# A change to a kernel

A Trainium2 kernel in Tile for eight cores. Each change is traced through the code before it is run; then its result is given, and at the end why.

## The inputs

From the reference program:

~~~python
D_MODEL = 1024
BATCH = 1
SEQ = 512
DEPTH = 1
CHUNK = 64
CONV_WIDTH = 31
CONV_DIM = D_MODEL
RWKV_DIM = D_MODEL
RWKV_HEAD = 64
RWKV_HEADS = RWKV_DIM // RWKV_HEAD
DECAY_LORA = 64
AAA_LORA = 64
GATE_LORA = 128
D_FF = 4 * D_MODEL
N_BRANCH = 2
RMS_EPS = 1e-6
LN_EPS = 1e-5
GN_EPS = 64e-5
RWKV_COLS = 3 * RWKV_DIM + DECAY_LORA + AAA_LORA + GATE_LORA
IN_COLS = 2 * CONV_DIM + RWKV_COLS + N_BRANCH * D_MODEL
kernel_name = 'hybrid_conformer_rwkv7_adaln_block'
_first_inputs = setup_float32
_narrow_inputs = setup_float32
~~~

The reference program's inputs, by name, type and shape, before any split over the cores:

~~~text
x: bfloat16 [1, 512, 1024]
c: bfloat16 [1, 1024]
w_ada: bfloat16 [1, 1024, 6144]
b_ada: bfloat16 [1, 6144]
g_norm1: bfloat16 [1, 1024]
w_in: bfloat16 [1, 1024, 7424]
conv_w: bfloat16 [1, 31, 1024]
conv_b: bfloat16 [1, 1024]
conv_ln_g: bfloat16 [1, 1024]
conv_ln_b: bfloat16 [1, 1024]
w_conv_pw: bfloat16 [1, 1024, 1024]
b_conv_pw: bfloat16 [1, 1024]
rwkv_mix: bfloat16 [1, 3328]
rwkv_w0: bfloat16 [1, 1024]
rwkv_w2: bfloat16 [1, 64, 1024]
rwkv_a0: bfloat16 [1, 1024]
rwkv_a2: bfloat16 [1, 64, 1024]
rwkv_g2: bfloat16 [1, 128, 1024]
rwkv_k_k: bfloat16 [1, 1024]
rwkv_k_a: bfloat16 [1, 1024]
rwkv_r_k: bfloat16 [1, 16, 64]
rwkv_gn_g: bfloat16 [1, 1024]
rwkv_gn_b: bfloat16 [1, 1024]
w_rwkv_o: bfloat16 [1, 1024, 1024]
w_out: bfloat16 [1, 1024, 1024]
g_norm2: bfloat16 [1, 1024]
w_ff1: bfloat16 [1, 1024, 4096]
w_ff2: bfloat16 [1, 4096, 1024]
g_final: bfloat16 [1024]
~~~

## The kernel

This version passes the check below. Parts that the changes do not touch are left out, as marked.

~~~python
import contextlib
import math
import numpy as np
import ml_dtypes
from concourse import mybir
import concourse.bass as bass
from concourse.libnrt import PhysicalAddress, get_dma_mask_from_physical, logical_to_physical_core_id
BF = mybir.dt.bfloat16
F32 = mybir.dt.float32
ACT = mybir.ActivationFunctionType
ALU = mybir.AluOpType
GROUPS = [list(range(8))]
A_DEC = math.exp(-0.5)
def input_shard_spec():
    ax = ("core_a", "core_b", "hbm")
    return {
        "conv_w": (None, None, ax),
        "conv_b": (None, ax),
        "rwkv_w0": (None, ax),
        "rwkv_w2": (None, None, ax),
        "rwkv_a0": (None, ax),
        "rwkv_a2": (None, None, ax),
        "rwkv_g2": (None, None, ax),
        "rwkv_k_k": (None, ax),
        "rwkv_k_a": (None, ax),
        "rwkv_r_k": (None, ax, None),
        "rwkv_gn_g": (None, ax),
        "rwkv_gn_b": (None, ax),
        "w_ff1": (None, None, ax),
        "w_ff2": (None, ax, None),
    }
def _consts():
    p = np.arange(128)[:, None]
    f64 = np.arange(64)[None, :]
    pp = p % 64
    su = (pp < f64).astype(np.float32)
    incl = (pp <= f64).astype(np.float32)
    sl = (pp > f64).astype(np.float32)
    b16 = (pp // 16 == f64 // 16).astype(np.float32)
    b32 = (pp // 32 == f64 // 32).astype(np.float32)
    f128 = np.arange(128)[None, :]
    ident = (p == f128).astype(np.float32)
    bo = (p // 64 == f128 // 64).astype(np.float32)
    tau = np.arange(65)[None, :]
    cu = (pp < tau).astype(np.float32) - (pp < 32).astype(np.float32)
    cum2 = np.concatenate([cu * (p // 64 == q) for q in range(2)], 1)
    parts = {
        "ident": ident,
        "bo": bo,
        "cen": ident - bo / 64.0,
        "sel": (p // 64 == np.arange(2)[None, :]).astype(np.float32),
        "sel64": (p // 64 == np.arange(2)[None, :]).astype(np.float32) / 64.0,
        "quadsum": (p % 32 == f128 % 32).astype(np.float32),
        "cum": cum2,
        "su": su,
        "incl": incl,
        "mDT": su * b16,
        "mE32T": su * b32 * (1 - b16),
        "mE64T": su * (1 - b32),
        "mD": sl * b16,
        "i64": (pp == f64).astype(np.float32),
    }
    off, cols, arrs = {}, 0, []
    for k, v in parts.items():
        off[k] = (cols, v.shape[1])
        cols += v.shape[1]
        arrs.append(v)
    return off, np.concatenate(arrs, 1).astype(ml_dtypes.bfloat16)
def kernel(tc, ins, outs):
    E = mybir.EngineType
    with tc.sbuf_pool(name="sb", bufs=1) as sb, tc.psum_pool(name="ps", bufs=1) as psp:
        stages = _body(tc, ins, outs, sb, psp)
        full, base = {E.PE, E.SP, E.Activation, E.DVE}, {E.PE, E.SP}
        anchors = []
        for engines in (full, full, full, full, full, {E.Pool, E.DVE, E.SP, E.Activation}):
            with contextlib.ExitStack() as es:
                if engines:
                    es.enter_context(tc.manual_schedule(engines=engines))
                for i in anchors:
                    es.enter_context(tc.issue_after(i.ins))
                anchors = next(stages, None) or []
def _body(tc, ins, outs, sb, psp):
    from concourse.kernels.custom_comms import mesh
    nc = tc.nc
    ins = {k: v[:] for k, v in ins.items()}
    out = outs[0]
    off, carr = _consts()
    cdram = nc.inline_tensor(carr, name="kconsts")
    V, S, G, PE, SP = nc.vector, nc.scalar, nc.gpsimd, nc.tensor, nc.sync
    SYNC = mybir.DependencyInfo(mybir.DependencyClass.Sync, mybir.DependencyReason.DATA)
    I32 = mybir.dt.int32
    cnt = [0]
    def T(shape, dt=BF, name=None, tag=None, bufs=None):
        if tag is None:
            return sb.tile(shape, dt, name=name)
        return sb.tile(shape, dt, name=name, tag=tag, bufs=bufs or 1)
    def P(tag, shape, dt=F32, bufs=None):
        cnt[0] += 1
        return psp.tile(shape, dt, tag=tag, name=f"{tag}{cnt[0]}", bufs=bufs)
    def PA(shape, dt=F32):
        return P("A", shape, dt, bufs=3)
    def PB(shape, dt=F32):
        return P("B", shape, dt, bufs=5)
    def gate(dma, after):
        tc.add_manual_dep(dma.ins, after.ins.name, SYNC, reason="gate")
        return dma
    RK = 0.375 ** 0.5
    def rsq(va, y, t):
        for _ in rsq_steps(va, y, t):
            pass
    def rsq_steps(va, y, t, yo=None):
        V.tensor_scalar(y.bitcast(I32), va.bitcast(I32), -0.5, 1594420397.0, ALU.mult, ALU.add)
        yield
        V.tensor_tensor(t, y, y, ALU.mult)
        yield
        V.tensor_tensor(t, t, va, ALU.mult)
        yield
        V.scalar_tensor_tensor(t, t, -2.0431732493, t, ALU.add, ALU.mult)
        yield
        V.scalar_tensor_tensor(y if yo is None else yo, t, 1.8761839244, y, ALU.add, ALU.mult)
        yield
    x_t = T([128, 4, 1024], BF, "x_t", "s_x")
    def ldx(eng, a):
        eng.dma_start(out=x_t[:, a, :], in_=ins["x"][0][a * 128:(a + 1) * 128, :])
    crow = T([8, 128], BF, "crow")
    idt = T([128, 128], BF, "idt")
    K = T([128, carr.shape[1]], BF, "K")
    wrm = T([128, 1], F32, "wrm")
    V.memset(wrm[:], 0.0)
    S.activation(wrm[:], wrm[:], ACT.Exp)
    ldx(SP, 0)
    SP.dma_start(out=crow[:], in_=ins["c"][0].rearrange("(r f) -> r f", f=128))
    SP.dma_start(out=idt[:], in_=cdram[:, 0:128])
    ldx(SP, 2)
    ldx(S, 1)
    ldx(S, 3)
    pidS = SP.partition_id()
    xo = T([128, 1024], BF, "xo")
    SP.dma_start(out=xo[0:64, :], in_=ins["x"][0][bass.ds(pidS * 64, 64), :])
    ada1 = T([128, 8, 256], BF, "ada1", "s_ada1")
    SP.dma_start(out=ada1[:], in_=ins["w_ada"][0][:, bass.ds(pidS * 256, 256)].rearrange("(k p) c -> p k c", p=128))
    wt = {}
    t = T([128, 8, 256], BF, "w_lora", "s_lora")
    SP.dma_start(out=t[:], in_=ins["w_in"][0][:, 5120:5376].rearrange("(k p) c -> p k c", p=128))
    wt["wa"], wt["g"] = t[:, :, 0:128], t[:, :, 128:256]
    ident = idt[:]
    def C(name, n=None):
        o, w = off[name]
        v = K[:, o:o + w]
        if n is not None:
            v = v.unsqueeze(1).to_broadcast([128, n, w])
        return v
    ones = T([128, 512], BF, "ones")
    V.memset(ones[:], 1.0)
    R1 = T([12, 128], BF, "R1")
    SP.dma_start(out=R1[0:3, :], in_=ins["rwkv_mix"][0, 0:3072].rearrange("(r f) -> r f", f=1024)[:, bass.ds(pidS * 128, 128)])
    SP.dma_start(out=R1[3:5, :], in_=ins["rwkv_mix"][0, 3072:3328].rearrange("(r f) -> r f", f=128))
    w2a2 = T([128, 128], BF, "w2a2")
    SP.dma_start(out=w2a2[0:64, :], in_=ins["rwkv_w2"][0])
    SP.dma_start(out=w2a2[64:128, :], in_=ins["rwkv_a2"][0])
    R2 = T([96, 128], BF, "R2")
    Rc = T([32, 128], BF, "Rc")
    V.memset(Rc[:], 0.0)
    V.memset(xo[64:128, :], 0.0)
    R3 = T([128, 128], BF, "R3")
    V.memset(R3[:], 0.0)
    cw = ins["conv_w"][0]
    g2 = T([128, 128], BF, "g2")
    G.dma_start(out=R2[0:48, :], in_=ins["b_ada"][0].rearrange("(r f) -> r f", f=128))
    G.dma_start(out=R2[48:56, :], in_=ins["g_norm1"][0].rearrange("(r f) -> r f", f=128))
    w0r = T([64, 128], BF, "w0r")
    V.memset(w0r[:], 0.0)
    for i, nm in enumerate(["rwkv_a0", "rwkv_k_k", "rwkv_k_a"]):
        G.dma_start(out=R1[5 + i:6 + i, :], in_=ins[nm])
    G.dma_start(out=w0r[0:1, :], in_=ins["rwkv_w0"])
    G.dma_start(out=R1[8:9, :], in_=ins["rwkv_r_k"].rearrange("a h j -> a (h j)"))
    G.dma_start(out=R1[9:10, :], in_=ins["rwkv_gn_g"])
    G.dma_start(out=R1[10:11, :], in_=ins["rwkv_gn_b"])
    G.dma_start(out=R1[11:12, :], in_=ins["conv_b"])
    ss1 = T([128, 5], F32, "ss1")
    V.memset(ss1[:], 1024.0)
    sqd = T([128, 2, 1024], BF, "sqd", "s_dg")
    def sq_act(a):
        S.activation(sqd[:, 0, :], x_t[:, a, :], ACT.Square, accum_out=ss1[:, a:a + 1])
    sq_act(0)
    sq_act(3)
    V.scalar_tensor_tensor(sqd[:, 1, :], x_t[:, 1, :], 1.0, x_t[:, 1, :], ALU.mult, ALU.mult, accum_out=ss1[:, 1:2])
    pc = PA([128, 8], BF)
    PE.transpose(pc[:], crow[:], idt[0:8, 0:8])
    ccol = T([128, 8], F32, "ccol")
    ce = T([128, 8], F32, "ce")
    sc = T([128, 8], BF, "sc")
    V.tensor_copy(ccol[:], pc[:])
    V.tensor_scalar(ce[:], ccol[:], -1.0, 80.0, ALU.mult, ALU.min)
    S.activation(ce[:], ce[:], ACT.Exp)
    V.tensor_scalar(ce[:], ce[:], 1.0, None, ALU.add)
    V.reciprocal(ce[:], ce[:])
    V.scalar_tensor_tensor(sqd[0:64, 1, :], xo[0:64, :], 1.0, xo[0:64, :], ALU.mult, ALU.mult, accum_out=ss1[0:64, 4:5])
    V.tensor_tensor(sc[:], ccol[:], ce[:], ALU.mult)
    sq_act(2)
    S.dma_start(out=Rc[0:15, :].rearrange("j (two c) -> j two c", two=2), in_=cw[0:30, 0:64].rearrange("(j two) c -> j two c", two=2))
    S.dma_start(out=Rc[15:16, 0:64], in_=cw[30:31, 0:64])
    S.dma_start(out=Rc[16:31, 64:128], in_=cw[0:30, 64:128].rearrange("(j two) c -> j two c", two=2)[:, 0, :])
    S.dma_start(out=Rc[16:31, 0:64], in_=cw[0:30, 64:128].rearrange("(j two) c -> j two c", two=2)[:, 1, :])
    S.dma_start(out=Rc[31:32, 64:128], in_=cw[30:31, 64:128])
    va1 = T([128, 5], F32, "va1")
    rs1 = T([128, 5], F32, "rs1")
    tn1 = T([128, 5], F32, "tn1")
    V.tensor_scalar(va1[:], ss1[:], RK / 1024, RK * 1e-6, ALU.mult, ALU.add)
    rsq(va1[:], rs1[:], tn1[:])
    def warm(n):
        pw = PB([128, 512])
        for _ in range(n):
            PE.matmul(pw[:], lhsT=ones[:, 0:128], rhs=ones[:], start=True, stop=True)
    warm(7)
    pm = PA([128, 2])
    for q in range(2):
        for k in range(8):
            PE.matmul(pm[:, q:q + 1], lhsT=ada1[:, k, q * 128:(q + 1) * 128], rhs=sc[:, k:k + 1], start=k == 0, stop=k == 7)
    mod1 = T([128, 2], F32, "mod1")
    i_mod1 = V.tensor_copy(mod1[:], pm[:])
    mg1 = T([128, 8, 2], F32, "mg1")
    mesh.tile_mesh_allgather_device(tc, mg1[:], mod1[:], "R p f -> S p R f", replica_groups=GROUPS)
    p2 = PA([128, 56], BF)
    PE.transpose(p2[:], R2[0:56, :], idt[0:56, 0:56])
    warm(2)
    col2 = T([128, 96], F32, "col2")
    wgrp = [T([128, 4, 8, 128], BF, f"wg{i}", f"s_w{i}") for i in range(2)]
    wslot = {"k": (0, 0), "r": (0, 1), "v": (0, 2), "za": (0, 3), "zb": (1, 0), "gc": (1, 1), "gr": (1, 2)}
    def load_w(name, off_c):
        g_, i_ = wslot[name]
        t = wgrp[g_][:, i_]
        src = ins["w_in"][0][:, bass.ds(pidS * 128 + off_c, 128)]
        wt[name] = t
        return SP.dma_start(out=t, in_=src.rearrange("(k p) c -> p k c", p=128))
    gate(load_w("k", 3072), i_mod1)
    dgr = T([128, 4, 128], BF, "dgr")
    dgo = T([64, 64], BF, "dgo")
    V.tensor_scalar(dgo[:], idt[0:64, 0:64], rs1[0:64, 4:5], None, ALU.mult)
    for a in range(4):
        V.tensor_scalar(dgr[:, a, :], ident, rs1[:, a:a + 1], None, ALU.mult)
    V.tensor_copy(col2[:, 0:56], p2[:])
    pho = [PA([128, 4, 64]) for _ in range(2)]
    for k in range(8):
        PE.matmul(pho[k // 4][:, k % 4, :], lhsT=xo[0:64, k * 128:(k + 1) * 128], rhs=dgo[:], start=True, stop=True)
    pxs = {}
    def trx(k):
        pxs[k] = PB([128, 512])
        for a in range(4):
            PE.matmul(pxs[k][:, a * 128:(a + 1) * 128], lhsT=x_t[:, a, k * 128:(k + 1) * 128], rhs=dgr[:, a, :], start=True, stop=True)
    trx(0)
    p1 = PA([128, 12], BF)
    PE.transpose(p1[:], R1[:], idt[0:12, 0:12])
# ... lines 254 to 261 left out
    ho = T([128, 8, 64], BF, "ho", "b14")
    def mod_evac(e, dst, src, k):
        if e:
            S.activation(dst, src, ACT.Identity, bias=md[:, k:k + 1], scale=s1[:, k:k + 1])
        else:
            V.tensor_scalar(dst, src, s1[:, k:k + 1], md[:, k:k + 1], ALU.mult, ALU.add)
    for k in range(8):
        mod_evac(k // 4, ho[:, k, :], pho[k // 4][:, k % 4, :], k)
# ... lines 270 to 274 left out
    KORD = list(range(8))
    def hev(k):
        mod_evac(k % 2 or k == 6, hT[:, k, :], pxs[k][:], k)
# ... lines 278 to 287 left out
    lall = T([128, 2, 8, 64], BF, "lall", "s_l")
    mesh.tile_mesh_allgather_device(tc, lall[:], lo[:], "R p a f -> S p a R f", replica_groups=GROUPS, stream="l")
    for k in range(2, 8):
        if k < 5:
# ... lines 292 to 299 left out
    gate(load_w("r", 2048), i_lo)
    SP.dma_start(out=K[:], in_=cdram[:])
    SP.dma_start(out=g2[:], in_=ins["rwkv_g2"][0])
    for nm, o_ in (("zb", 1024), ("za", 0), ("v", 4096), ("gc", 5376), ("gr", 6400)):
        i_ld = gate(load_w(nm, o_), i_lo)
# ... lines 305 to 310 left out
    def fill(n):
        while n > 0 and queue:
            kind, f = queue.pop(0)
            f()
            if kind:
                n -= kind
    def drain():
        while queue and queue[0][0] == 0:
            queue.pop(0)[1]()
    def need(key):
        while key not in st:
            assert queue, key
            kind, f = queue.pop(0)
            f()
    def pmm(p, name, k):
        kk = KORD[k]
        PE.matmul(p[:], lhsT=wt[name][:, kk, :], rhs=hT[:, kk, :], start=k == 0, stop=k == 7)
    def proj(name, alloc=PB):
        p = alloc([128, 512])
        for k in range(8):
            pmm(p, name, k)
        return p
    def sm_a(name, p, u):
        S.activation(u[:], p[:], ACT.Copy, scale=omix[name])
    def sm_b(name, p, u):
        V.scalar_tensor_tensor(u[:, 1:512], p[:, 0:511], mixc[name], u[:, 1:512], ALU.mult, ALU.add)
    def shift_mix(name, p):
        u = T([128, 512], BF, "u_" + name, {"wa": "b10", "g": "b11"}.get(name))
        sm_a(name, p, u)
        sm_b(name, p, u)
        return u
    st = {}
    def q_proj(name):
        def mk(k):
            def f():
                if k == 0:
                    st["p" + name] = PA([128, 512])
                pmm(st["p" + name], name, k)
            return f
        for k in range(8):
            queue.append((1, mk(k)))
    def q_op(f):
        queue.append((0, f))
# ... lines 354 to 356 left out
    def o_sma(nm, u):
        def f():
            sm_a(nm, st["p" + nm], u)
            st["u_" + nm] = 1
        return f
    def o_tz():
        S.activation(tz[:], st["pzb"][:], ACT.Tanh, scale=0.5)
# ... lines 364 to 409 left out
    Em = T([128, 8, 64], BF, "Em")
    nh_ = [slice(0, 4), slice(4, 8)]
    for i in range(2):
        S.activation(Ep[:, nh_[i], :], pcc[i][:], ACT.Exp, scale=-A_DEC)
        S.activation(Em[:, nh_[i], :], pcc[i][:, :, 1:65], ACT.Exp, scale=A_DEC)
    def tok_bcast(p, src, blocks):
        for b in blocks:
            for h in range(2):
                PE.matmul(p[h * 64:h * 64 + 64, (b - blocks[0]) * 128:(b - blocks[0] + 1) * 128], lhsT=src[:, b, h:h + 1].to_broadcast([128, 64]), rhs=ident, start=True, stop=True)
# ... lines 419 to 421 left out
    AR = T([128, 2, 8, 64], BF, "AR")
    def c3(t_):
        return t_[:].rearrange("p (n t) -> p n t", t=64)
# ... lines 425 to 447 left out
    for i, nm in enumerate(["g_norm2", "conv_ln_g", "conv_ln_b", "b_conv_pw"]):
        SP.dma_start(out=R3[8 * i:8 + 8 * i, :], in_=ins[nm][0].rearrange("(r f) -> r f", f=128))
    SP.dma_start(out=R3[32:40, :], in_=ins["g_final"].rearrange("(r f) -> r f", f=128))
    hist = [i_ld]
    def paced(dma):
        if len(hist) >= 3:
            gate(dma, hist[-3])
        hist.append(dma)
# ... lines 456 to 459 left out
    def load_big(nm):
        t = T([128, 8, 1024], BF, nm, "s_pw" if nm == "w_conv_pw" else None)
        for q_ in range(3 if nm == "w_out" else 4):
            paced(SP.dma_start(out=t[:, q_ * 2:q_ * 2 + 2, :], in_=ins[nm][0][q_ * 256:(q_ + 1) * 256, :].rearrange("(k p) c -> p k c", p=128)))
        big[nm] = t
    load_big("w_conv_pw")
    ada2 = T([128, 8, 512], BF, "ada2", "s_ada2")
    for q_ in range(2):
        paced(SP.dma_start(out=ada2[:, q_ * 4:q_ * 4 + 4, :], in_=ins["w_ada"][0][q_ * 512:(q_ + 1) * 512, bass.ds(pidS * 512 + 2048, 512)].rearrange("(k p) c -> p k c", p=128)))
    load_big("w_rwkv_o")
    load_big("w_out")
    def blk(n):
        return n // 2, (n % 2) * 64
    RA = [PB([128, 4, 64]) for h in range(2)]
    Lp = [PB([128, 4, 64]) for h in range(2)]
    HS = [slice(0, 64), slice(64, 128)]
    def hn(f):
        for n in range(8):
            b, o = blk(n)
            for h in range(2):
                f(h, n, b, o, HS[h])
# ... lines 481 to 493 left out
    for nm, lst in (("mE32T", ET32), ("mE64T", ET64)):
        for h in range(2):
            t = T([128, 4, 64], BF, f"{nm}{h}")
            G.tensor_tensor(t[:], Lr[h][:], C(nm, 4), ALU.mult)
            lst.append(t)
    def smm(dst, l, r, eye=None, add=None):
        for b in range(4):
            for o in (0, 64):
                if add is not None:
                    PE.matmul(dst[o:o + 64, b, :], lhsT=i64t[o:o + 64, :], rhs=add[o:o + 64, b, :], start=True, stop=False)
                    PE.matmul(dst[o:o + 64, b, :], lhsT=l[o:o + 64, b, :], rhs=r[o:o + 64, b, :], start=False, stop=True)
                    continue
                if eye is not None:
                    PE.matmul(dst[o:o + 64, b, :], lhsT=eye[o:o + 64, b, :], rhs=i64t[o:o + 64, :], start=True, stop=False)
                PE.matmul(dst[o:o + 64, b, :], lhsT=l[o:o + 64, b, :], rhs=r[o:o + 64, b, :], start=eye is None, stop=True)
    def evac(e, dst, src):
        return V.tensor_copy(dst, src) if e == 0 else S.copy(dst, src)
    step = [0]
    def hop(copies, adds, between=None, bal=False, split=False):
        step[0] += 1
        res, pend = [], []
        for h in range(2):
# ... lines 516 to 521 left out
            if as_:
                pa2 = PB([128, len(as_), 4, 64])
                for j, (l, r, z) in enumerate(as_):
                    smm(pa2[:, j], l, r, add=z if split and h else None)
            out_ = []
            if cs:
                t = T([128, len(cs), 4, 64], BF, f"ic{step[0]}_{h}", f"ic{h}", 3)
                evac(h if bal else 1, t[:], pc_[:])
                out_ += [t[:, j] for j in range(len(cs))]
            if as_:
# ... lines 532 to 542 left out
    AV = T([128, 4, 2, 128], BF, "AV")
# ... lines 544 to 550 left out
    def aux_AV():
        pt = PB([128, 4, 128], BF)
        for b in range(4):
            PE.transpose(pt[:, b, :], AR[:, 0, 2 * b:2 * b + 2, :].rearrange("p a t -> p (a t)"), ident)
        S.copy(AV[:, :, :, 0:64], pt[:].rearrange("p b (h j) -> p b h j", h=2))
    def aux_T(dst, src):
        pt = PB([128, 4, 128], BF)
        for b in range(4):
            PE.transpose(pt[:, b, :], src[:, b * 128:(b + 1) * 128], ident)
        S.copy(dst[:], pt[:])
    def aux_vT():
        pt = PB([128, 4, 128])
        for b in range(4):
            PE.matmul(pt[:, b, :], lhsT=u_v[:, b * 128:(b + 1) * 128], rhs=C("cen"), start=True, stop=True)
        S.copy(vT[:], pt[:])
    def aux_KM():
        ts = [PB([128, 4, 128]) for h in range(2)]
        hn(lambda h, n, b, o, hs: PE.matmul(ts[h][o:o + 64, b, :], lhsT=kh[hs, n * 64:n * 64 + 64], rhs=AR[hs, :, n, :], start=True, stop=True))
        mk = K[:, off["su"][0]:off["su"][0] + 128].unsqueeze(1).to_broadcast([128, 4, 128])
        for h in range(2):
            KM[h] = T([128, 4, 128], BF, f"KM{h}")
        V.tensor_tensor(KM[0][:], ts[0][:], mk, ALU.mult)
        S.copy(KM[1][:], ts[1][:])
        for c0, c1 in ((0, 64), (64, 128)):
            G.tensor_tensor(KM[1][:, :, c0:c1], KM[1][:, :, c0:c1], mk[:, :, c0:c1], ALU.mult)
    def aux_LM():
        ts = [PB([128, 4, 64]) for h in range(2)]
        hn(lambda h, n, b, o, hs: PE.matmul(ts[h][o:o + 64, b, :], lhsT=bh[hs, n * 64:n * 64 + 64], rhs=AR[hs, 1, n, :], start=True, stop=True))
        for h in range(2):
            LMr[h] = T([128, 4, 64], BF, f"LM{h}")
            V.tensor_tensor(LMr[h][:], ts[h][:], C("incl", 4), ALU.mult)
    def aux_pl():
        pl = PB([128, 4, 2, 64])
        for h in range(2):
            for n in range(8):
                b, o = blk(n)
                PE.matmul(pl[o:o + 64, b, h, :], lhsT=KM[h][o:o + 64, b, 0:64], rhs=vT[o:o + 64, b, h * 64:h * 64 + 64], start=True, stop=True)
        V.tensor_copy(AV[:, 0:2, :, 64:128], pl[:, 0:2])
        S.copy(AV[:, 2:4, :, 64:128], pl[:, 2:4])
    Zp = [T([128, 544], BF, f"zp{i}") for i in range(2)]
    for i in range(2):
        lo, hi = (0, 64) if i == 0 else (64, 0)
        G.memset(Zp[i][lo:lo + 64, 0:30], 0.0)
        G.memset(Zp[i][lo:lo + 64, 542:544], 0.0)
# ... lines 595 to 600 left out
    def o_zc0():
        V.tensor_scalar(tz[:], tz[:], 0.5, 0.5, ALU.mult, ALU.add)
        V.tensor_tensor(Zp[0][0:64, 30:542], st["pza"][0:64, :], tz[0:64, :], ALU.mult)
    def o_zc1():
        V.tensor_tensor(Zp[1][64:128, 30:542], st["pza"][64:128, :], tz[64:128, :], ALU.mult)
    def o_zs():
        V.tensor_copy(Zp[0][64:128, 0:542], Zp[0][0:64, 1:543])
        S.copy(Zp[1][0:64, 0:542], Zp[1][64:128, 1:543])
    def q_conv(j0, j1):
        def mk(j):
            def f():
                if j == 0:
                    st["pcv"] = PA([128, 512])
                for i in range(2):
                    PE.matmul(st["pcv"][i * 64:i * 64 + 64, :], lhsT=dg[:, i, j, :], rhs=Zp[i][:, 2 * j:2 * j + 512], start=j == 0, stop=j == 15)
            return f
        for j in range(j0, j1):
            queue.append((1, mk(j)))
    def o_cv():
        st["snz"] = S.activation(snz, st["pcv"][:].rearrange("p (d t) -> p d t", t=64), ACT.Identity, bias=c_cb)
        mesh.tile_mesh_alltoall_device(tc, rcz, snz, replica_groups=GROUPS, stream="z")
        gate(SP.dma_start(out=big["w_out"][:, 6:8, :], in_=ins["w_out"][0][768:1024, :].rearrange("(k p) c -> p k c", p=128)), st["snz"])
        st["z"] = 1
    tts = {}
    def o_gate(i, nm):
        def f():
            tt = T([128, 512], BF, "t_" + nm)
            S.activation(tt[:], st["p" + nm][:], ACT.Tanh, scale=0.5)
            tts[nm] = tt
        return f
    def o_gate2(i, nm):
        def f():
            st["sng"] = V.tensor_scalar(sng[:, :, i, :], tts[nm][:].rearrange("p (d t) -> p d t", t=64), 0.5, 0.5, ALU.mult, ALU.add)
            if i == 1:
                mesh.tile_mesh_alltoall_device(tc, rcg.rearrange("p r a t -> p r (a t)"), sng.rearrange("p r a t -> p r (a t)"), replica_groups=GROUPS, stream="g")
        return f
    u_g = T([128, 512], BF, "u_g", "b11")
# ... lines 638 to 644 left out
    def o_g1():
        G.tensor_scalar(u_g[:], g_raw, omix["g"], None, ALU.mult)
        V.scalar_tensor_tensor(u_g[:, 1:512], g_raw[:, 0:511], mixc["g"], u_g[:, 1:512], ALU.mult, ALU.add)
    def o_g2():
        S.activation(tg[:], u_g[:], ACT.Tanh, scale=0.5)
        G.tensor_scalar(tg[:], tg[:], 0.5, 0.5, ALU.mult, ALU.add)
    def o_g3():
        st["pgg"] = PA([128, 512])
        PE.matmul(st["pgg"][:], lhsT=g2[:], rhs=tg[:], start=True, stop=True)
        st["pbn"] = PA([128, 512])
        PE.matmul(st["pbn"][:], lhsT=brk[:], rhs=rk[:], start=True, stop=True)
    def o_g4():
        S.copy(gg[:], st["pgg"][:])
        S.activation(G1[:], st["pgg"][:], ACT.Copy, scale=gng)
        st["G1"] = 1
    def o_g5():
        S.copy(bon[:], st["pbn"][:])
        G.tensor_tensor(bon[:], bon[:], u_v[:], ALU.mult)
    def o_g6():
        S.activation(bon[:], bon[:], ACT.Identity, bias=gnb)
        G.tensor_tensor(B2[:], bon[:], gg[:], ALU.mult)
        st["B2"] = 1
    mod2 = T([128, 4], F32, "mod2")
    mg2 = T([128, 8, 4], F32, "mg2")
    def mod2_mm(q0, q1):
        pm2 = PB([128, q1 - q0])
        for q_ in range(q0, q1):
            for k in range(8):
                PE.matmul(pm2[:, q_ - q0:q_ - q0 + 1], lhsT=ada2[:, k, q_ * 128:(q_ + 1) * 128], rhs=sc[:, k:k + 1], start=k == 0, stop=k == 7)
        S.copy(mod2[:, q0:q1], pm2[:])
        if q1 == 4:
            mesh.tile_mesh_allgather_device(tc, mg2[:], mod2[:], "R p f -> S p R f", replica_groups=GROUPS, stream="m")
    colb = T([128, 24], BF, "colb")
    def o_p3():
        p3 = PA([128, 40])
        PE.matmul(p3[:], lhsT=R3[:], rhs=ident[:, 0:40], start=True, stop=True)
        S.copy(col2[:, 56:96], p3[:])
        S.copy(colb[:], p3[:, 8:32])
    xT = T([128, 8, 64], BF, "xT", "b1")
    def o_xT():
        pxo = PA([128, 8, 64])
        for k in range(8):
            PE.matmul(pxo[:, k, :], lhsT=xo[:, k * 128:(k + 1) * 128], rhs=ident[:, 0:64], start=True, stop=True)
        S.copy(xT[:], pxo[:])
# ... lines 689 to 697 left out
    def btw(n, *fs):
        def f():
            fill(n)
            for g_ in fs:
                g_()
        return f
    def zadd():
        for h in range(2):
            t = T([128, 4, 64], BF, f"Z1{h}")
            V.tensor_tensor(t[:], DT[h][:], C("i64", 4), ALU.add)
            Z.append(t)
    def u_rb():
        sm_b("r", st["pr"], u_r)
# ... lines 711 to 729 left out
    ZF = [zf[h][0] for h in range(2)]
    WU = []
# ... lines 732 to 743 left out
    Q = T([128, 8, 64], BF, "Q")
    Y1 = T([128, 8, 64], F32, "Y1")
    def pairs(f):
        for b in range(4):
            for par in range(2):
                for h in range(2):
                    f(par, slice(par * 64, par * 64 + 64), b, h, HS[h])
    tg_, th_ = [None, None], [None, None]
    for lst, par in ((tg_, 1), (th_, 1), (th_, 0), (tg_, 0)):
        lst[par] = PB([128, 4, 64])
    cht = PB([128, 8, 64])
    def gmm(par, os, b, h, hh):
        PE.matmul(tg_[par][hh, b, :], lhsT=WU[h][os, b, 0:64], rhs=bT[os, b, hh], start=True, stop=False)
        PE.matmul(tg_[par][hh, b, :], lhsT=i64t[os, :], rhs=i64t[os, :], start=False, stop=True)
    def hmm(par, os, b, h, hh):
        PE.matmul(th_[par][hh, b, :], lhsT=bT[os, b, hh], rhs=WU[h][os, b, 64:128], start=True, stop=False)
        PE.matmul(th_[par][hh, b, :], lhsT=kT[os, b, hh], rhs=vT[os, b, hh], start=False, stop=True)
    pairs(gmm)
    pairs(hmm)
    def hs_ev(par):
        return V.tensor_tensor(Hs[:, par::2, :], th_[par][:], dd[:, par::2].unsqueeze(2).to_broadcast([128, 4, 64]), ALU.mult)
    def gm_ev(par):
        for h in range(2):
            i_ = S.copy(Gm[par][HS[h], :, h, :], tg_[par][HS[h]])
        return i_
# ... lines 769 to 785 left out
    def gn_a(n0, n1, pv, b0):
        cs = slice(n0 * 64, n1 * 64)
        w = (n1 - n0) * 64
        pY = PB([128, w])
        for n in range(n0, n1):
            for h in range(2):
                hh = slice(h * 64, h * 64 + 64)
                PE.matmul(pY[hh, (n - n0) * 64:(n - n0) * 64 + 64], lhsT=St[hh, n, :], rhs=Q[hh, n, :], start=True, stop=True)
        V.tensor_tensor(d_[:, cs], pY[:], Y1f[:, cs], ALU.add)
        S.activation(dsq[:, cs], d_[:, cs], ACT.Square)
        def fin_():
            for b in range(n0 // 2, n1 // 2):
                PE.matmul(pv[:, b - b0, :], lhsT=dsq[:, b * 128:(b + 1) * 128], rhs=C("sel64"), start=True, stop=True)
        return fin_
    def gn_b(b0, b1, pv):
        s_ = slice(b0, b1)
        V.tensor_scalar(gv[:, s_], pv[:], RK, RK * 64e-5, ALU.mult, ALU.add)
        yield
        yield from rsq_steps(gv[:, s_], gy[:, s_], gt[:, s_], gb[:, s_])
    def gn_m(n0, n1):
        need("G1")
        cs = slice(n0 * 64, n1 * 64)
        V.tensor_tensor(dgm[:, cs], d_[:, cs], G1[:, cs], ALU.mult)
    def tokproj(w, act, o0, o1):
        p = PA([128, o1 - o0, 64])
        for o in range(o0, o1):
            for k in range(8):
                st["i_tp"] = PE.matmul(p[:, o - o0, :], lhsT=w[:, k, o * 128:(o + 1) * 128], rhs=act[:, k, :], start=k == 0, stop=k == 7)
        return p
    gps = {}
    def gn_bc(n0, n1):
        gps[n0] = PB([128, (n1 - n0) * 64])
        tok_bcast(gps[n0], gb, range(n0 // 2, n1 // 2))
    def gn_mul(n0, n1):
        cs = slice(n0 * 64, n1 * 64)
        V.tensor_tensor(dgm[:, cs], gps[n0][:], dgm[:, cs], ALU.mult)
    def gn_add(n0, n1):
        need("B2")
        cs = slice(n0 * 64, n1 * 64)
        return V.tensor_tensor(y2[:, cs], dgm[:, cs], B2[:, cs], ALU.add)
    def bc8(col, n=8):
        return col.unsqueeze(2).to_broadcast([128, n, 64])
    def bct(row, n=8):
        return row.unsqueeze(1).to_broadcast([128, n, 64])
# ... lines 830 to 833 left out
    def ln_a():
        need("z")
        pmn = PA([128, 64])
        for k in range(8):
            PE.matmul(pmn[:], lhsT=ones[:, 0:128], rhs=rcz[:, k, :], start=k == 0, stop=k == 7)
        st["mu"] = V.tensor_scalar(mu[:], pmn[:], 1.0 / 1024, None, ALU.mult)
        for q in (slice(0, 4), slice(4, 8)):
            G.tensor_tensor(dz[:, q], rcz[:, q], bct(mu[:], 4), ALU.subtract)
            S.activation(dzs[:, q], dz[:, q], ACT.Square)
    def ln_d():
        G.tensor_tensor(hzb[:, 0], dz[:], bc8(colb[:, 0:8]), ALU.mult)
# ... lines 845 to 849 left out
    def ln_b1():
        pvr = PB([128, 64])
        for k in range(8):
            PE.matmul(pvr[:], lhsT=ones[:, 0:128], rhs=dzs[:, k, :], start=k == 0, stop=k == 7)
        st["pvr"] = pvr
    def ln_b2():
# ... lines 856 to 858 left out
        xn, hz, tz2 = hzb[:, 0], hzb[:, 1], hzb[:, 2]
        hq = [slice(0, 4), slice(4, 8)]
        def ma(q):
            V.tensor_tensor(hz[:, q], xn[:, q], bct(yrb[:], 4), ALU.mult)
            if q.start == 0:
                yield
            V.tensor_tensor(hz[:, q], hz[:, q], bc8(colb[:, q.start + 8:q.stop + 8], 4), ALU.add)
            S.activation(tz2[:, q], hz[:, q], ACT.Tanh, scale=0.5)
# ... lines 867 to 872 left out
    def qmm(par, os, b, h, hh):
        PE.matmul(tq[par][hh, b, :], lhsT=WU[h][os, b, 0:64], rhs=LMr[h][os, b, :], start=True, stop=True)
# ... lines 875 to 877 left out
    def chain(n, split=False):
        if split:
            for h in range(2):
                PE.matmul(cht[HS[h], n, :], lhsT=Gm[n % 2][:, n // 2, h, :], rhs=St[:, n, :], start=True, stop=True)
        else:
            PE.matmul(cht[:, n, :], lhsT=Gm[n % 2][:, n // 2].rearrange("p h j -> p (h j)"), rhs=St[:, n, :], start=True, stop=True)
        return V.scalar_tensor_tensor(St[:, n + 1, :], cht[:, n, :], dd[:, n:n + 1], Hs[:, n, :], ALU.mult, ALU.add)
    def q_ev(par):
        V.tensor_tensor(Q[:, par::2, :], tq[par][:], AR[:, 1, par::2, :], ALU.add)
# ... lines 887 to 889 left out
    def ymm(par, os, b, h, hh):
        PE.matmul(ty[par][hh, b, :], lhsT=WU[h][os, b, 64:128], rhs=LMr[h][os, b, :], start=True, stop=False)
        PE.matmul(ty[par][hh, b, :], lhsT=vT[os, b, hh], rhs=KM[h][os, b, 64:128], start=False, stop=True)
# ... lines 893 to 950 left out
    next(lb)
    mesh.tile_mesh_alltoall_device(tc, y2r[:], y2s[:], replica_groups=GROUPS, stream="y")
    next(lb)
    next(lb)
    fill(100)
    mod2_mm(2, 4)
    o_gate2(0, "gc")()
    next(lb)
    next(lb)
    next(lb)
    o_gate2(1, "gr")()
    po = [tokproj(big["w_rwkv_o"], y2r, 4 * hf, 4 * hf + 4) for hf in range(2)]
    yc = T([128, 8, 64], BF, "yc")
    mt = T([128, 8, 64], BF, "mt", "b3")
    for i_zs in lb:
        pass
    for hf in range(2):
        os_ = slice(4 * hf, 4 * hf + 4)
        G.tensor_tensor(yc[:, os_], rcg[:, os_, 0, :], bc8(colb[:, 16 + 4 * hf:20 + 4 * hf], 4), ALU.mult)
        i_mt = V.tensor_tensor(mt[:, os_], po[hf][:], rcg[:, os_, 1, :], ALU.mult)
    G.tensor_tensor(md[:, 16:48], mg2[:].rearrange("p a b -> p (a b)"), col2[:, 16:48], ALU.add)
    gate1 = md[:, 16:24]
    s2 = T([128, 8], F32, "s2")
    G.tensor_scalar(s2[:], md[:, 32:40], 1.0, None, ALU.add)
    G.tensor_tensor(s2[:], s2[:], col2[:, 56:64], ALU.mult)
    g1s = T([128, 8], F32, "g1s")
    G.tensor_tensor(g1s[:], gate1, s2[:], ALU.mult)
    xTs = T([128, 8, 64], F32, "xTs", "f1")
    sh2b = T([128, 8], BF, "sh2b")
    G.tensor_copy(sh2b[:], md[:, 24:32])
    gfinb = T([128, 8], BF, "gfinb")
    G.tensor_copy(gfinb[:], col2[:, 88:96])
    yield [i_mt, st["i_tp"]]
    mrg = T([128, 8, 64], BF, "mrg", "b8")
    mu_ = T([128, 8, 64], BF, "mu_")
    ppw = [PB([128, 4, 64]) for hf in range(2)]
    for kq in range(2):
        for hf in range(2):
            for j in range(4):
                o = 4 * hf + j
                for k in range(4 * kq, 4 * kq + 4):
                    PE.matmul(ppw[hf][:, j, :], lhsT=big["w_conv_pw"][:, k, o * 128:(o + 1) * 128], rhs=zs[:, k, :], start=j == 0 and k == 0, stop=j == 3 and k == 7, skip_group_check=True)
    gfbc = T([128, 256], BF, "gfbc")
    for srcc, dst in ((gfinb, gfbc),):
        pb_ = PA([128, 2, 128])
        for j in range(2):
            for q in range(4):
                k = 2 * q + j
                PE.matmul(pb_[q * 32:q * 32 + 32, j, :], lhsT=srcc[:, k:k + 1].to_broadcast([128, 32]), rhs=ident, start=True, stop=True, tile_position=(0, q * 32))
        S.copy(dst[:], pb_[:].rearrange("p a b -> p (a b)"))
    half = [slice(0, 4), slice(4, 8)]
    def o_mu(hf):
        V.scalar_tensor_tensor(mu_[:, half[hf]], ppw[hf][:], 0.5, rcg[:, half[hf], 0, :], ALU.mult, ALU.mult)
    def o_add(dst, a_, b_, hf):
        V.tensor_tensor(dst[:, half[hf]], a_[:, half[hf]], b_[:, half[hf]], ALU.add)
    o_add(mt, mt, yc, 0)
    o_add(mt, mt, yc, 1)
    o_mu(0)
    o_add(mrg, mu_, mt, 0)
    o_mu(1)
    o_add(mrg, mu_, mt, 1)
    for os_ in half:
        V.tensor_tensor(xTs[:, os_], xT[:, os_], bc8(s2[:, os_], 4), ALU.mult)
    ff1 = T([128, 8, 512], BF, "ff1", "s_w0")
    for q_ in range(2):
        gate(SP.dma_start(out=ff1[:, q_ * 4:q_ * 4 + 4, :], in_=ins["w_ff1"][0][q_ * 512:(q_ + 1) * 512, :].rearrange("(k p) c -> p k c", p=128)), (st["snz"], st["sng"])[q_])
    ff2 = T([128, 4, 1024], BF, "ff2", "s_w1")
    for q_ in range(2):
        gate(SP.dma_start(out=ff2[:, q_ * 2:q_ * 2 + 2, :], in_=ins["w_ff2"][0][q_ * 256:(q_ + 1) * 256, :].rearrange("(k p) c -> p k c", p=128)), i_zs)
    x1 = T([128, 8, 64], F32, "x1", "f0")
    sq2 = T([128, 8, 64], BF, "sq2", "b4")
    HP = [(0, 2), (2, 4), (4, 8)]
    h2 = T([128, 8, 64], BF, "h2")
    hall_ = T([128, 8 * 512], BF, "hall", "s_xs")
    hall = [hall_[:, 512 * a_:512 * b_].rearrange("p (s k t) -> p s k t", s=8, t=64) for a_, b_ in HP]
    pout = [PB([128, b_ - a_, 64]) for a_, b_ in HP]
    oslot = [(i, o - a_, o == b_ - 1) for i, (a_, b_) in enumerate(HP) for o in range(a_, b_)]
    def out_mm(o0, o1, kh_):
        for o in range(o0, o1):
            for k in range(4 * kh_, 4 * kh_ + 4):
                i, j, e = oslot[o]
                PE.matmul(pout[i][:, j, :], lhsT=big["w_out"][:, k, o * 128:(o + 1) * 128], rhs=mrg[:, k, :], start=j == 0 and k == 0, stop=e and k == 7, skip_group_check=True)
    out_mm(0, 5, 0)
    for i, (o0, o1) in enumerate(HP):
        if i == 2:
            out_mm(5, 8, 0)
        out_mm(o0, o1, 1)
        for o in range(o0, o1):
            V.scalar_tensor_tensor(h2[:, o, :], pout[i][:, oslot[o][1], :], g1s[:, o:o + 1], xTs[:, o, :], ALU.mult, ALU.add)
        mesh.tile_mesh_allgather_device(tc, hall[i].rearrange("p s k t -> p s (k t)"), h2[:, o0:o1].rearrange("p k t -> p (k t)"), "R p f -> S p R f", replica_groups=GROUPS, stream=f"h{i}")
    for i, (o0, o1) in enumerate(HP):
        for o in range(o0, o1):
            i_x1 = V.scalar_tensor_tensor(x1[:, o, :], pout[i][:, oslot[o][1], :], gate1[:, o:o + 1], xT[:, o, :], ALU.mult, ALU.add)
    for hf in range(2):
        os_ = slice(4 * hf, 4 * hf + 4)
        S.activation(sq2[:, os_], x1[:, os_], ACT.Square)
    pfb = PA([128, 4])
    for f in range(4):
        for k in range(8):
            PE.matmul(pfb[:, f:f + 1], lhsT=ff1[:, k, f * 128:(f + 1) * 128], rhs=sh2b[:, k:k + 1], start=k == 0, stop=k == 7)
    fb = T([128, 4], F32, "fb")
    V.tensor_copy(fb[:], pfb[:])
    hr = T([128, 2, 4, 512], BF, "hr", "s_ada2")
    hid, rl = hr[:, 0], hr[:, 1]
    fz = T([128, 2, 512], F32, "fz", "s_ada1")
    r2a = T([128, 8, 64], F32, "r2a", "s_l")
    r2f = r2a[:].rearrange("p a b -> p (a b)")
    hsf = T([128, 128], F32, "hsf")
    x1t = T([128, 512], BF, "x1t", "b2")
    pf4 = [PB([128, 8, 64]) for _ in range(4)]
    for i, (k0, k1) in enumerate(HP):
        for f in range(4):
            for k in range(k0, k1):
                i_mm = PE.matmul(pf4[f][:], lhsT=ff1[:, k, f * 128:(f + 1) * 128], rhs=hall[i][:, :, k - k0, :], start=k == 0, stop=k == 7)
            if i == 1 and f == 0:
                ps2 = PA([128, 64])
                for k in range(8):
                    PE.matmul(ps2[:], lhsT=ones[:, 0:128], rhs=sq2[:, k, :], start=k == 0, stop=k == 7)
                x1b = T([128, 8, 64], BF, "x1b", "b6")
                S.copy(x1b[:], x1[:])
                v2 = T([128, 64], F32, "v2")
                r2 = T([128, 64], F32, "r2")
                t2 = T([128, 64], F32, "t2")
                V.tensor_scalar(v2[:], ps2[:], RK / 1024, RK * 1e-6, ALU.mult, ALU.add)
                rsq(v2[:], r2[:], t2[:])
                mesh.tile_mesh_allgather_device(tc, r2a[:], r2[:], "R p f -> S p R f", replica_groups=GROUPS, stream="r")
                px1 = PB([128, 2, 2, 128], BF)
                for hv in range(2):
                    for j in range(2):
                        for q in range(4):
                            PE.transpose(px1[q * 32:q * 32 + 32, hv, j, :], x1b[:, 2 * q + j, hv * 32:hv * 32 + 32], ident, tile_position=(0, q * 32))
                gate(V.tensor_copy(hsf[:], C("quadsum")), i_x1)
                i_x1t = V.tensor_copy(x1t[:], px1[:].rearrange("p h a b -> p (h a b)"))
            if i == 2:
                V.tensor_tensor(fz[:, f % 2], pf4[f][:].rearrange("p a b -> p (a b)"), r2f, ALU.mult)
                S.activation(rl[:, f, :], fz[:, f % 2], ACT.Relu, bias=fb[:, f:f + 1])
                if f:
                    V.tensor_tensor(hid[:, f - 1, :], rl[:, f - 1, :], rl[:, f - 1, :], ALU.mult)
    V.tensor_tensor(hid[:, 3, :], rl[:, 3, :], rl[:, 3, :], ALU.mult)
    PIECES = [(0, 256), (256, 128), (384, 128)]
    fs = T([128, 8 * 512], BF, "fs_", "s_hT")
    fr = T([128, 8 * 512], BF, "fr_", "s_pw")
    ss3 = T([128, 3], F32, "ss3")
    sq3 = T([128, 512], BF, "sq3", "b5")
    def pv_(t_, c0, w):
        return t_[:, 8 * c0:8 * (c0 + w)].rearrange("p (d c) -> p d c", d=8)
    def ff2_mm(p, h, b, f):
        PE.matmul(p[:], lhsT=ff2[:, f, b * 128:(b + 1) * 128], rhs=hid[:, f, :].rearrange("p (d h t) -> p h d t", d=8, h=2)[:, h], start=f == 0, stop=f == 3)
    def ff2_out(e, dst, src, b):
        g_ = md[:, 40 + b:41 + b]
        if e:
            S.activation(dst, src, ACT.Copy, scale=g_)
        else:
            V.tensor_scalar(dst, src, g_, None, ALU.mult)
    of = T([128, 2, 256], BF, "of", "b6")
    fin = T([128, 2, 8, 256], BF, "fin", "s_x")
    fo = T([128, 2, 8, 256], BF, "fo", "s_xs")
    r3 = [T([128, 1], F32, f"r3{h}") for h in range(2)]
    v3 = [T([128, 1], F32, f"v3{h}") for h in range(2)]
    r3a = [T([128, 8], F32, f"r3a{h}") for h in range(2)]
    nh = T([128, 1], F32, "nh")
    G.memset(nh[:], -0.5)
    gate(G.memset(fin[:], 0.0), i_x1t)
    for h in range(2):
        G.memset(r3a[h][:], 0.0)
    def reduce_piece(pi):
        c0, w = PIECES[pi]
        h, c = c0 // 256, c0 % 256
        n = w // 128
        p = PA([128, n, 128])
        for q in range(4):
            PE.matmul(p[q * 32:q * 32 + 32], lhsT=ident[:, q * 32:q * 32 + 32], rhs=x1t[:, c0:c0 + w].rearrange("p (a b) -> p a b", a=n), start=True, stop=False, tile_position=(0, q * 32), skip_group_check=True)
        for r in range(8):
            for j in range(n):
                for q in range(4):
                    b = n * q + j
                    PE.matmul(p[q * 32:q * 32 + 32, j, :], lhsT=pv_(fr, c0, w)[:, r, b * 32:b * 32 + 32], rhs=ident, start=False, stop=r == 7, tile_position=(0, q * 32), skip_group_check=True)
        pf_ = p[:].rearrange("p a b -> p (a b)")
        i_sq = S.activation(sq3[:, c0:c0 + w], pf_, ACT.Square, accum_out=ss3[:, pi:pi + 1])
        V.tensor_tensor(of[:, h, c:c + w], pf_, gfbc[:, c:c + w], ALU.mult)
        return i_sq
    def a2a(pi):
        c0, w = PIECES[pi]
        mesh.tile_mesh_alltoall_device(tc, pv_(fr, c0, w), pv_(fs, c0, w), replica_groups=GROUPS, stream=f"f{pi}")
    def ff2_half(h):
        if h == 0:
            dst = pv_(fs, 0, 256)
            ps8 = [(PA if i < 3 else PB)([128, 8, 32]) for i in range(6)]
            for f in range(4):
                for b in range(6):
                    ff2_mm(ps8[b], 0, b, f)
            for b in range(8):
                if b >= 6:
                    ps8.append(PB([128, 8, 32]))
                    for f in range(4):
                        ff2_mm(ps8[b], 0, b, f)
                ff2_out(b % 2, dst[:, :, b * 32:b * 32 + 32], ps8[b][:], b)
            a2a(0)
            return
        for j in range(2):
            dst = pv_(fs, 256 + 128 * j, 128)
            for q in range(4):
                p = PB([128, 8, 32])
                for f in range(4):
                    ff2_mm(p, 1, 2 * q + j, f)
                if q < 3:
                    ff2_out(q % 2, dst[:, :, q * 32:q * 32 + 32], p[:], 2 * q + j)
                else:
                    for e in range(2):
                        ds_ = slice(4 * e, 4 * e + 4)
                        ff2_out(e, dst[:, ds_, q * 32:q * 32 + 32], p[:, ds_], 2 * q + j)
            a2a(1 + j)
    def norm(h, pis):
        pf = PB([128, 1])
        for pi in pis:
            PE.matmul(pf[:], lhsT=hsf[:], rhs=ss3[:, pi:pi + 1], start=pi == pis[0], stop=pi == pis[-1])
        return V.tensor_scalar(v3[h][:], pf[:], 1 / 1024, 1e-6, ALU.mult, ALU.add)
    ff2_half(0)
    ff2_half(1)
    reduce_piece(0)
    norm(0, [0])
    reduce_piece(1)
    i_sq = reduce_piece(2)
    yield [i_sq, norm(1, [1, 2])]
    with tc.collective(replica_groups=GROUPS, shared_outs=[fin[:, 0], fin[:, 1], r3a[0][:], r3a[1][:]], sems=3, stream="gather") as tcc:
        for arm in tc.SwitchCoreId([mybir.EngineType.Pool], n=128):
            rank = arm.logical % 8
            first = arm.logical - rank
            root = PhysicalAddress.from_phys(logical_to_physical_core_id(first, arm.node_id_4, trn_type="TRN2"))
            mask = get_dma_mask_from_physical(arm.pa.phys, root.phys)
            eng = [e for e in range(16) if mask >> e & 1][:8]
            for h in range(2):
                kw = dict(remote_sem=tcc.sems[h], local_sem=tcc.sems[2], pid=root.pnc, routing_id=root.rid, dma_engine_mask=sum(1 << e for e in eng))
                tcc.remote_dma(fin[:, h, rank, :], of[:, h, :], **kw)
                G.tensor_tensor(r3[h][:], v3[h][:], nh[:], ALU.pow)
                tcc.remote_dma(r3a[h][:, rank:rank + 1], r3[h][:], **kw)
            tcc.wait_inc(tcc.sems[2], 32, acquire_for_writing=[of[:], r3[0][:], r3[1][:]], block_collective=True)
            if rank == 0:
                for h in range(2):
                    tcc.wait_inc(tcc.sems[h], 128, acquire=[fin[:, h], r3a[h][:]])
    outv = out[0].rearrange("(s h t) (q c) -> s h q t c", t=32, h=2, q=4)
    stores = []
    for h, groups in ((0, ((0, 2), (2, 5), (5, 8))), (1, ((0, 4), (4, 8)))):
        for ra, rb in groups:
            for r in range(ra, rb):
                if r in (1, 4, 7):
                    S.activation(fo[:, h, r, :], fin[:, h, r, :], ACT.Copy, scale=r3a[h][:, r:r + 1])
                else:
                    V.tensor_scalar(fo[:, h, r, :], fin[:, h, r, :], r3a[h][:, r:r + 1], None, ALU.mult)
            stores.append((h, ra, rb))
    with tc.If(pidS == 0):
        for h, ra, rb in stores:
            for r in range(ra, rb):
                SP.dma_start(out=outv[r, h], in_=fo[:, h, r, :])
~~~

## The check

Each version is built for the chip and then run in the instruction-level simulator with its race detector on. The run must end, and the outputs must be finite and agree with the reference within bounds. A version can fail by a data race, a semaphore race, a deadlock, NaN or inf, wrong values, a read of memory that it has not written, or a refusal by the build. The simulator fills memory that was never written with NaN and refuses most reads of bytes that still belong to an earlier tile. Tile gives a tile its slot at its first write; tiles of one tag take their slots in the order in which the code first writes them, while other ready work may be reordered; a deadlock over slots is found when the kernel is built.

## Change 1, to the kernel above

~~~diff
--- before.py
+++ after.py
@@ -50,7 +50,7 @@
         "cen": ident - bo / 64.0,
         "sel": (p // 64 == np.arange(2)[None, :]).astype(np.float32),
         "sel64": (p // 64 == np.arange(2)[None, :]).astype(np.float32) / 64.0,
-        "quadsum": (p % 32 == f128 % 32).astype(np.float32),
+        "quadsum": (p % 32 == f128 // 4).astype(np.float32),
         "cum": cum2,
         "su": su,
         "incl": incl,
@@ -1153,12 +1153,7 @@
                 p = PB([128, 8, 32])
                 for f in range(4):
                     ff2_mm(p, 1, 2 * q + j, f)
-                if q < 3:
-                    ff2_out(q % 2, dst[:, :, q * 32:q * 32 + 32], p[:], 2 * q + j)
-                else:
-                    for e in range(2):
-                        ds_ = slice(4 * e, 4 * e + 4)
-                        ff2_out(e, dst[:, ds_, q * 32:q * 32 + 32], p[:, ds_], 2 * q + j)
+                ff2_out(q % 2, dst[:, :, q * 32:q * 32 + 32], p[:], 2 * q + j)
             a2a(1 + j)
     def norm(h, pis):
         pf = PB([128, 1])
@@ -1168,11 +1163,11 @@
     ff2_half(0)
     ff2_half(1)
     reduce_piece(0)
+    reduce_piece(1)
     norm(0, [0])
-    reduce_piece(1)
     i_sq = reduce_piece(2)
     yield [i_sq, norm(1, [1, 2])]
-    with tc.collective(replica_groups=GROUPS, shared_outs=[fin[:, 0], fin[:, 1], r3a[0][:], r3a[1][:]], sems=3, stream="gather") as tcc:
+    with tc.collective(replica_groups=GROUPS, shared_outs=[fin[:, 0], fin[:, 1], r3a[0][:], r3a[1][:]], sems=2, stream="gather") as tcc:
         for arm in tc.SwitchCoreId([mybir.EngineType.Pool], n=128):
             rank = arm.logical % 8
             first = arm.logical - rank
@@ -1180,15 +1175,14 @@
             mask = get_dma_mask_from_physical(arm.pa.phys, root.phys)
             eng = [e for e in range(16) if mask >> e & 1][:8]
             for h in range(2):
-                kw = dict(remote_sem=tcc.sems[h], local_sem=tcc.sems[2], pid=root.pnc, routing_id=root.rid, dma_engine_mask=sum(1 << e for e in eng))
-                tcc.remote_dma(fin[:, h, rank, :], of[:, h, :], **kw)
+                kw = dict(remote_sem=tcc.sems[h], pid=root.pnc, routing_id=root.rid, dma_engine_mask=sum(1 << e for e in eng))
+                tcc.remote_dma_fused([bass.RemoteDMATransfer(dma_engine_mask=1 << e, pieces=[([of[q * 32 + u * 16:q * 32 + u * 16 + 16, h, :]], [bass.Dst(fin[u * 64 + q:u * 64 + 64:4, h, rank, :], rid=root.rid, pnc=root.pnc, write_sem=tcc.sems[h].sem)])], forms=[bass.DmaForm("plain")]) for e, (q, u) in zip(eng, [(q, u) for q in range(4) for u in range(2)])])
                 G.tensor_tensor(r3[h][:], v3[h][:], nh[:], ALU.pow)
                 tcc.remote_dma(r3a[h][:, rank:rank + 1], r3[h][:], **kw)
-            tcc.wait_inc(tcc.sems[2], 32, acquire_for_writing=[of[:], r3[0][:], r3[1][:]], block_collective=True)
             if rank == 0:
                 for h in range(2):
                     tcc.wait_inc(tcc.sems[h], 128, acquire=[fin[:, h], r3a[h][:]])
-    outv = out[0].rearrange("(s h t) (q c) -> s h q t c", t=32, h=2, q=4)
+    outv = out[0].rearrange("(s h t) (q c) -> (t q) h s c", t=32, h=2, q=4)
     stores = []
     for h, groups in ((0, ((0, 2), (2, 5), (5, 8))), (1, ((0, 4), (4, 8)))):
         for ra, rb in groups:
@@ -1200,5 +1194,4 @@
             stores.append((h, ra, rb))
     with tc.If(pidS == 0):
         for h, ra, rb in stores:
-            for r in range(ra, rb):
-                SP.dma_start(out=outv[r, h], in_=fo[:, h, r, :])
+            SP.dma_start(out=outv[:, h, ra:rb, :], in_=fo[:, h, ra:rb, :])
~~~

### Trace

1. Hunks, in order.
   - `quadsum` in `_consts`: same [128,128] shape, new mask. It reaches `hsf` and so `v3`, `r3`, `r3a`.
   - `ff2_half(1)`: the q = 3 split over two engines becomes one `ff2_out`. Touches a tag B bank and `fs` columns.
   - `norm(0, [0])` moves behind `reduce_piece(1)`. Touches tags A and B, `ss3`, `v3[0]`.
   - Collective: `sems=3` becomes 2 and `local_sem` goes. The `fin` send becomes `remote_dma_fused` with eight transfers, and the wait on `sems[2]` goes.
   - `outv` gets a new layout. The store loop over r becomes one DMA per group.

2. The mask. `norm` computes `lhsT=hsf[:]`, `rhs=ss3[:, pi:pi+1]`, so output partition m is the sum over k of hsf[k, m]·ss3[k].
   - Before: k % 32 == m % 32, so m held the token m % 32.
   - Now: k % 32 == m // 4. For m = 0 to 3, k is in {0, 32, 64, 96}, token 0. For m = 66, m // 4 = 16, so k is in {16, 48, 80, 112}. For m = 127, token 31.
   - Each column has four ones, so the sum over the four quads is complete. `v3`, `r3` and the `r3a` column on partition m now belong to token m // 4. The data in `fin` must follow that order.

3. Does `fin` arrive in that order? In `reduce_piece`, `p[q * 32:q * 32 + 32]` puts token t of column quarter q on partition 32q + t, and `of` keeps it.
   - The source slice is `of[q*32+u*16 : +16, h, :]`, tokens t = 16u + i, i from 0 to 15.
   - The destination `fin[u*64+q : u*64+64 : 4, h, rank, :]` has partitions 64u + q + 4i = 4t + q.
   - q=0, u=0: source 0..15 goes to 0, 4, ..., 60. q=1, u=1: source 48..63 goes to 65, 69, ..., 125. q=3, u=1: source 112..127 goes to 67, 71, ..., 127. Each count is ceil((64 − q)/4) = 16.
   - The eight pairs cover all 128 partitions once. Partition 4t + q belongs to token (4t + q) // 4 = t, which is what step 2 gives. Scaling `fin[:, h, r, :]` by `r3a[h][:, r:r+1]` pairs each row with its own token.

4. Is a partition step of 4 legal in the destination? The one-row rule for dim 0 binds compute engines. The Trainium skill's DMA page says that the DGE takes the partition from dim 0, and here the stride lies in dim 0 only. The other dimension is a contiguous run of 256 bf16, 512 bytes, which stays inside its row. `fin` is also zeroed by `G.memset(fin[:], 0.0)`, so no byte is unwritten on any core.

5. The output view. `"(s h t) (q c) -> (t q) h s c"` on rows of 1024: q steps 256 and t steps 1024 = 4·256, so the pair (t q) merges to one step of 256 with 128 entries. s steps 64·1024 and h steps 32·1024.
   - Partition 4t + q goes to row 64s + 32h + t, columns 256q onward, matching step 3.
   - Group (0, 0, 2) stores [128, 2, 256] from `fo[:, 0, 0:2, :]`. Group (1, 4, 8) stores [128, 4, 256]. The groups cover r 0..7 in both halves, each byte of the output once. Each `fo` slice is written by `S.activation` (r = 1, 4, 7) or `V.tensor_scalar` ahead of its store, and Tile tracks those reads.

6. Semaphore counts. In the passing code the wait is 128 on `sems[h]`. Each of 8 ranks sends two DMAs per h over a mask of 8 engines, so 8·2·8 = 128 at one increment per engine. The local wait of 32 = 2·2·8 confirms that unit.
   - Now: eight transfers, each with a one-bit mask and `write_sem=tcc.sems[h].sem`, give 8. The `r3a` send with `remote_sem=tcc.sems[h]` gives 8. That is 16 per rank and 128 in all, provided one fused transfer posts one increment, as its single engine suggests.
   - `zip(eng, ...)` pairs eight engines with eight (q, u); none is dropped while `eng` has 8, which the count of 128 already required.
   - Could the wait pass early? It needs every increment of both sends for that h, and h = 0 and h = 1 use separate semaphores.

7. What went with `sems[2]`? That wait covered `acquire_for_writing=[of[:], r3[0][:], r3[1][:]]`, telling Tile that the sources were free to overwrite.
   - Does anything write them afterwards? `of` is tag "b6", and after the collective only `fo` is written, tag "s_xs", whose earlier tenant is `hall`. `r3[h]` has its own tiles. In the loop, h = 1 writes `r3[1]` while the h = 0 sends read `r3[0]` and `of[:, 0]`; these are disjoint.
   - So no later write can meet an unfinished read of the sources. A core with rank above 0 may go on while its sends run, and its stores sit under `tc.If(pidS == 0)`.
   - Rank 0 waits for all arrivals, its own included, before `fin` and `r3a` are read. On other cores `fin` is scaled into an `fo` that is never stored, and no core sends into their `fin`, since every send goes to `root`.
   - Whether the builder insists on a `local_sem` or on a `block_collective` wait is not shown in the printed lines. No remaining line refers to `tcc.sems[2]`, so `sems=2` has no dangling index.

8. Is `of` complete before the fused send? Its writer is `V.tensor_tensor(of[:, h, c:c + w], ...)`. The send passes `of` as an access pattern to a `tcc` method, as `remote_dma` did, and Tile orders accesses from access patterns. The last yield's anchors also stand before it: `norm(1, [1, 2])` on DVE follows all of the `of` writes in DVE program order. `r3[h]` is computed on Pool right before its send, as before.

9. The q = 3 branch. `ff2_out(1, dst[:, :, 96:128], p[:], 2q + j)` runs on ScalarE over all 8 × 32 columns. The removed halves ds 0..4 and 4..8 covered the same bytes with the same gate `md[:, 40+b]`. One reader of the bank instead of two also removes a possible bank conflict. `a2a(1 + j)` follows as before, and `fs` is fully written: q 0..3 × 32 = 128 columns.

10. The move of `norm(0, [0])`. It needs `ss3[:, 0:1]` from `reduce_piece(0)`, still earlier. `reduce_piece(1)` takes a tag A slot (3 bufs), and `norm` one of five tag B slots. The tag B tiles before it are freed by `ff2_out` reads that wait for nothing later. PE now does piece 1, which waits for `a2a(1)`, before `norm(0)`. `a2a(1)` depends only on `ff2_half(1)`, earlier on every core, so no cycle forms. `v3[0]` is still written before Pool's `pow`.

11. Weighing. Mask, destination stride and output view agree for first, middle and last partitions. Counts add to 128, and no source is rewritten. The riskiest new access is the strided remote write of `fin` read after `wait_inc(tcc.sems[h], 128, acquire=[fin[:, h], r3a[h][:]])`, and that line closes it. The residual doubt is the builder's treatment of sends without a local semaphore. The forecast is a pass.

Verdict before the run: it passes the check (chance of passing: 73 in 100).

### Result

The version passed the check.

## Why change 1 passed

A near version deadlocked:

~~~text
concourse.bass_interp.DeadlockException: Deadlock detected!
 Core 2 deadlocked waiting for Sem123 (Activation_88), sem=94 is_ge 100 in instruction I-6038
 Core 2 deadlocked waiting for Sem106 (collective_5_88), sem=16 is_ge 144 in instruction I-6003
~~~

From that version to this one:

~~~diff
--- before.py
+++ after.py
@@ -1168,5 +1168,5 @@
     i_sq = reduce_piece(2)
     yield [i_sq, norm(1, [1, 2])]
-    with tc.collective(replica_groups=GROUPS, shared_outs=[fin[:, 0], fin[:, 1], r3a[0][:], r3a[1][:]], sems=3, stream="gather") as tcc:
+    with tc.collective(replica_groups=GROUPS, shared_outs=[fin[:, 0], fin[:, 1], r3a[0][:], r3a[1][:]], sems=2, stream="gather") as tcc:
         for arm in tc.SwitchCoreId([mybir.EngineType.Pool], n=128):
             rank = arm.logical % 8
@@ -1176,9 +1176,8 @@
             eng = [e for e in range(16) if mask >> e & 1][:8]
             for h in range(2):
-                kw = dict(remote_sem=tcc.sems[h], local_sem=tcc.sems[2], pid=root.pnc, routing_id=root.rid, dma_engine_mask=sum(1 << e for e in eng))
+                kw = dict(remote_sem=tcc.sems[h], pid=root.pnc, routing_id=root.rid, dma_engine_mask=sum(1 << e for e in eng))
                 tcc.remote_dma_fused([bass.RemoteDMATransfer(dma_engine_mask=1 << e, pieces=[([of[q * 32 + u * 16:q * 32 + u * 16 + 16, h, :]], [bass.Dst(fin[u * 64 + q:u * 64 + 64:4, h, rank, :], rid=root.rid, pnc=root.pnc, write_sem=tcc.sems[h].sem)])], forms=[bass.DmaForm("plain")]) for e, (q, u) in zip(eng, [(q, u) for q in range(4) for u in range(2)])])
                 G.tensor_tensor(r3[h][:], v3[h][:], nh[:], ALU.pow)
                 tcc.remote_dma(r3a[h][:, rank:rank + 1], r3[h][:], **kw)
-            tcc.wait_inc(tcc.sems[2], 32, acquire_for_writing=[of[:], r3[0][:], r3[1][:]], block_collective=True)
             if rank == 0:
                 for h in range(2):
~~~

The easiest place to break is the pairing of local increments with `tcc.wait_inc(tcc.sems[2], 32, ..., block_collective=True)`. In the code, `remote_dma_fused(...)` is not given `**kw`; its only semaphore is `write_sem=tcc.sems[h].sem`. With the old `kw`, only the two `r3a` sends name `local_sem=tcc.sems[2]`: 2·8 = 16, half of the 32 announced. The passing version drops `local_sem` and that wait together, so no count stays unpaid.

The near version keeps both. With `block_collective=True` the wait executes on Pool, so Pool stops at 16 of 32.

The message fits, though it does not name the Pool wait. Core 2 is not the root, so nobody sends to its `sems[h]`; the join must pad the 128 there. Likely Sem106 is such a slot, holding 16 from before and needing 16 + 128 = 144; the stuck Pool never pads it. ScalarE, probably held at a scaling of `fin`, then stays at 94 of 100.

The wait can go because nothing rewrites `of`, `r3[0]` or `r3[1]` later, and rank 0 still waits through `tcc.wait_inc(tcc.sems[h], 128, acquire=[fin[:, h], r3a[h][:]])`: 8 ranks × (8 + 8) = 128. The deciding rule, that an announced count must be raised, comes from the code and from how a blocking wait runs: it holds Pool until the count is there.

The trace in hindsight. The forecast was right. Steps 6 and 7 decided it: 8 fused increments plus 8 from `r3a` give 16 per rank and 128 in all, and no later write meets the sources of the dropped wait. Two supporting remarks do not hold. In step 8 the yield's anchors do not order the send: `tc.issue_after` only queues instructions of the anchor's own engine, DVE or ScalarE, while the send is on Pool; the tracked read of `of` orders it. In step 9 there was no possible bank conflict to remove, since Tile already puts two engines' accesses to one PSUM bank of a tile in order. Step 7 did not count what the kept wait would have received, 16 of 32, although the missing `**kw` shows it. Two doubts rested on guesses about the builder: one increment per fused transfer, and sends without `local_sem`. The simulator pass settles both for the checker. Step 4's strided remote destination also passed there; on a chip it was not run.

To carry over. When a send is replaced by a form that takes its semaphores separately, recount every semaphore the old arguments raised, the local one included, and check each announced count, above all one with `block_collective=True`, against the increments still sent.
